# A change to a kernel

A Trainium2 kernel in raw Bass. Each change is traced through the code before it is run; then its result is given, and at the end why.

## The inputs

From the reference program:

~~~python
D_MODEL = 1024
BATCH = 1
SEQ = 512
DEPTH = 2
CHUNK = 64
Q_BLOCK = 128
PLE_DIM = 256
MIX_WIDTH = D_MODEL // 2
POOL_WINDOWS = (2, 4, 8, 16)
POOL_GROUPS = len(POOL_WINDOWS)
POOL_GROUP_DIM = MIX_WIDTH // POOL_GROUPS
CONV_WIDTH = 3
ATTN_HEADS = 4
ATTN_HEAD_DIM = MIX_WIDTH // (2 * ATTN_HEADS)
ATTN_V_DIM = 2 * ATTN_HEAD_DIM
ATTN_QK_WIDTH = ATTN_HEADS * 2 * ATTN_HEAD_DIM
ATTN_V_WIDTH = ATTN_HEADS * ATTN_V_DIM
N_BRANCHES = 3
D_IN = 4 * MIX_WIDTH + 2 * ATTN_QK_WIDTH + ATTN_V_WIDTH + N_BRANCHES * D_MODEL
D_FF = 4 * D_MODEL
EPS = 1e-6
NEG_INF = -1e30
GRID_W = 64
CTX_LEN = 256
N_EVEN = (DEPTH + 1) // 2
N_ODD = DEPTH // 2
N_MOD = 6
D_FF_2 = 4 * D_MODEL
HEAD_DIM = D_MODEL // 16
MLA_HEADS = 8
MLA_NOPE = HEAD_DIM
MLA_ROPE = HEAD_DIM // 2
MLA_V = HEAD_DIM
MLA_Q_LORA = 3 * D_MODEL // 8
MLA_KV_LORA = D_MODEL // 4
GQA_HEADS = 8
GQA_KV_HEADS = 2
GQA_DIM = HEAD_DIM
ATTN_IN = sum(ATTN_PARTS)
MIX_WIDTH_2 = MLA_HEADS * MLA_V + GQA_HEADS * GQA_DIM
def setup_inputs(seed=0):
    out = dict(first_inputs(seed))
    for name, value in second_inputs(seed + 1).items():
        if name != "x":
            out[name + "_2"] = value
    return out
def setup_inputs(seed=0):
    import zlib
    import numpy as np
    out = dict(_drawn_inputs(seed))
    spreads = {}
    factors = {'lam_q1': 4.707,
     'lam_q2': 3.337,
     'norm_ple_g': 3.513,
     'ctx_2': 7.004,
     'norm2_g_2': 8.0,
     'a_q_a_g_2': 8.0,
     'a_w_q_b_2': 5.865,
     'a_kv_a_g_2': 8.0,
     'a_q_norm_g_2': 33.458,
     'a_k_norm_g_2': 32.538,
     'h_f_freq_2': 25.332,
     'final_g_2': 2.736,
     'h_w_in_2': 3.159,
     'h_conv_w_2': 3.365,
     'h_conv_b_2': 8.0,
     'h_f_w1_2': 3.28,
     'h_f_w2_2': 3.31,
     'h_f_b2_2': 3.405,
     'h_f_w3_2': 3.234,
     'h_f_b3_2': 7.055,
     'h_f_w4_2': 3.024,
     'h_skip_2': 8.0,
     'h_w_out_2': 3.19}
    for name, (base, spread) in spreads.items():
        noise = np.random.default_rng([zlib.crc32(name.encode()), seed]).standard_normal(out[name].shape)
        drawn = base * np.exp(spread * noise) if base else spread * noise
        out[name] = jnp.asarray(drawn.astype(out[name].dtype))
    for name, factor in factors.items():
        out[name] = (out[name] * factor).astype(out[name].dtype)
    return out
~~~

## The kernel

This version passes the check below. Parts that the changes do not touch are left out, as marked.

~~~python
import math
from contextlib import ExitStack
import numpy as np
import concourse.bass as bass
from concourse import mybir
F32 = mybir.dt.float32
FR = mybir.dt.float32r
ALU = mybir.AluOpType
ACT = mybir.ActivationFunctionType
AXX = mybir.AxisListType.X
S = 512
D = 1024
NC = 256
EPS = 1e-6
# ... lines 15 to 63 left out
def tables():
    t = np.arange(S)
    row, col = (t // 64).astype(np.float32), (t % 64).astype(np.float32)
# ... lines 67 to 73 left out
    M = [np.concatenate([np.full((64, S), x), table(f, 8)], 0) for f, x in ((np.cos, 1.0), (np.sin, 0.0))]
    M = [np.concatenate([m, np.zeros((32, S))], 0) for m in M]
# ... lines 76 to 155 left out
        both = [piece(B, 0, 128 * k, 1, 128 * (h + x), 64) for k in range(2) for x in range(2)]
# ... lines 157 to 178 left out
        self.value, self.count, self.owner, self.bank, self.place = {}, {}, {}, {}, {}
        self.counted = False
class Lane:
    def __init__(self, name, book, eng=None, sems=None):
        self.name, self.book, self.eng, self.sems = name, book, eng, sems
        self.held, self.ins, self.sig, self.steps = {}, None, None, 0
# ... lines 185 to 187 left out
    def then_inc(self, sem, key, by=1):
        at = SHARED.get(sem, sem)
        if self.eng is None:
            n = self.book.count[at] = self.book.count.get(at, 0) + by
            assert (sem, key) not in self.book.value, (sem, key)
            assert at == sem or self.book.owner.setdefault(at, self.name) == self.name, (sem, key)
            self.book.value[sem, key] = n
        else:
            self.ins.then_inc(self.sems[at], by)
        self.sig = (sem, key)
        return self
    def wait_ge(self, sem, key):
        if self.eng is None:
            return
        n, at = self.book.value[sem, key], SHARED.get(sem, sem)
        if self.held.get(at, 0) < n:
            self.eng.wait_ge(self.sems[at], n)
            self.held[at] = n
    def settle(self):
        if self.sig is None:
            self.steps += 1
            self.then_inc(self.name + "_step", self.steps)
        self.wait_ge(*self.sig)
    def matmul(self, out, w, x, start, stop):
        return self.put(self.eng and self.eng.matmul(out, w, x, start=start, stop=stop, skip_group_check=True))
    def transpose(self, out, in_, ident):
        return self.put(self.eng and self.eng.transpose(out, in_, ident))
    def activation(self, out, in_, func, **kw):
        return self.put(self.eng and self.eng.activation(out, in_, func, **kw))
    def tensor_tensor(self, out, a, b, op):
        return self.put(self.eng and self.eng.tensor_tensor(out, a, b, op))
    def tensor_scalar(self, out, a, s1, s2, op0, op1=None):
        if op1 is None:
            return self.put(self.eng and self.eng.tensor_scalar(out, a, s1, None, op0))
        return self.put(self.eng and self.eng.tensor_scalar(out, a, s1, s2, op0, op1))
    def stt(self, out, a, s, b, op0, op1, **kw):
        return self.put(self.eng and self.eng.scalar_tensor_tensor(out=out, in0=a, scalar=s, in1=b, op0=op0, op1=op1, **kw))
# ... lines 225 to 238 left out
    def take(self, lane, *freed):
        i = self.n % len(self.places)
        for e in self.free[i]:
            lane.wait_ge(*e)
        self.free[i] = freed
        self.n += 1
        return self.places[i]
def allocate(nc, ctx):
    _, NP = param_columns()
    def sb(name, shape, dt=F32):
        return ctx.enter_context(nc.sbuf_tensor(name, shape, dt))
    def twice(name, other, shape):
        first = nc.sbuf_tensor(name, shape, F32)
# ... lines 252 to 255 left out
    for name in ("UH", "UL"):
        first = nc.sbuf_tensor(name + "P", [128, 8 * S], F32)
# ... lines 258 to 260 left out
    FA, FB = twice("FA", "FB", [128, 14336])
    Hs, HB = twice("Hs", "HB", [128, 8, S])
    return dict(
        FA=FA, FB=FB, Hs=Hs, HB=HB, **stream,
        raw=sb("raw", [128, RAWS * RAWN]), wh=sb("wh", [128, PLACES * RAWN], FR),
        wl=sb("wl", [128, PLACES * RAWN], FR),
        RH=sb("RH", [128, 8, S], FR), RL=sb("RL", [128, 8, S], FR),
        SC=sb("SC", [128, 4, 528]), PB=sb("PB", [128, 2304]), PR=sb("PR", [128, NP]),
        CO=sb("CO", [128, sum(CWIDTH)]), ST=sb("ST", [128, 8, 8]), MOD=sb("MOD", [128, 2, 48, 2]),
        RQ=sb("RQ", [128, 36]), MC=sb("MC", [128, 32]), XS=sb("XS", [128, 32]), SH=sb("SH", [128, 8, 2], FR),
        PS=ctx.enter_context(nc.psum_tensor("PS", [128, 8 * 512], F32)))
# ... lines 272 to 277 left out
MUL, ADD, SUB, MAX = ALU.mult, ALU.add, ALU.subtract, ALU.max
# ... lines 279 to 294 left out
    return 2 if (part, M, q, j) in (("up", 3, 0, 1), ("up", 2, 0, 1), ("up", 2, 0, 2), ("dn", 1, 3, 1)) else 1
def build(nc, aps, bufs, ctx, plan, offset):
    at, _ = param_columns()
    Hs, UH, UL, raw, wh, wl, RH, RL, FA, SC, PB, PR, CO, ST, MOD, MC, XS, SH, PS = (bufs[n] for n in (
        "Hs", "UH", "UL", "raw", "wh", "wl", "RH", "RL", "FA", "SC", "PB", "PR", "CO", "ST", "MOD", "MC", "XS", "SH", "PS"))
    FB, HB, RQ, UHP, ULP = bufs["FB"], bufs["HB"], bufs["RQ"], bufs["UHP"], bufs["ULP"]
# ... lines 301 to 312 left out
    ident, ones = co["ident"], co["ones"]
    def col(name, l, j=0, p=128):
        c = at[(name, l)] + j
        return PR[0:p, c:c + 1]
    def ps(key, n=512, p=128, o=0):
        b = book.bank[key] if book.counted else 0
        return PS[0:p, 512 * b + o:512 * b + o + n]
# ... lines 320 to 328 left out
    def scr(key, a=16, b=528, p=128):
        return sc(book.place[key] if book.counted else 0, a, b, p)
# ... lines 331 to 343 left out
    def pair(tag, o, n=128):
        if tag == ("cs",):
            return FB[:, CS + o:CS + o + n], FB[:, CS + 2048 + o:CS + 2048 + o + n]
        if tag == ("ct",):
            return HB[:, o:o + n], HB[:, 2048 + o:2048 + o + n]
        i = index[tag]
        a = (place[i] % PLACES) * RAWN + o
        return (wh[0:plan[i][2], a:a + n], wl[0:plan[i][2], a:a + n])
    SSQ = PB[:, 1792:2304]
    FQ = PB[:, 0:512]
    Z, T = [PB[:, 1024:1536], SSQ, sc(2), sc(3)], [PB[:, 0:512], PB[:, 512:1024]]
    NST = ST[:, 7, 0:4]
# ... lines 356 to 358 left out
    def hid(M, k):
        return R(k) if M == 3 else U(k)
# ... lines 361 to 382 left out
    def x_made(n, k, first=False):
# ... lines 384 to 389 left out
    def h_made(n, k):
        if n == 0:
            return ("ld_x%d" % (k // 2), 0)
        if n in (1, 4):
            return ("h_wo", (n // 3, k))
        if n in (2, 5):
            return ("h_dn", (n // 3, 3, k))
        if n in (3, 6):
            return ("h_pl", (n // 3 - 1, k))
        if n == 7:
            return ("h_aw", k)
        if n == 9:
            return ("h_ho", k)
        return ("h_dn", (2 if n == 8 else 3, 3, k))
# ... lines 404 to 427 left out
    def tensor_program(p):
        spare = list(range(8))
        freed = {b: () for b in range(8)}
        def take(key, *frees, of=range(8), held=False):
            b = next(x for x in spare if x in of)
            spare.remove(b)
            if not held:
                spare.append(b)
            for e in freed[b]:
                p.wait_ge(*e)
            freed[b] = frees
            book.bank[key] = b
            return b
# ... lines 441 to 443 left out
        def three(out, pair_w, pair_x, start, stop):
            (a, b), (x, y) = pair_w, pair_x
            p.matmul(out, a, x, start, False)
            p.matmul(out, a, y, False, False)
            return p.matmul(out, b, x, False, stop)
# ... lines 449 to 494 left out
        def second_x(tag, keys, frees, n):
# ... lines 496 to 498 left out
            for k in range(8):
                for m, key in enumerate(keys):
                    three(ps(key), pair(tag, 256 * k + 128 * m), X(n, k), k == 0, k == 7)
# ... lines 502 to 507 left out
        def shift_products(tag, n):
            take(("ws", n), ("ws", n))
            p.wait_ge("gain", n)
            for m in range(2):
                for k in range(8):
                    for i, w in enumerate(pair(tag, 256 * k + 128 * m)):
                        p.matmul(ps(("ws", n), 2, o=2 * m), w, SH[:, k, :], k == 0 and i == 0, k == 7 and i == 1)
            p.then_inc("sum", ("ws", n))
        def square_sums(n):
            take(("ms", n), ("rs", n) if n < 10 else ("ms", n))
            p.wait_ge("ssq", (n, 6))
            p.wait_ge("h_sq", (n, 7))
            out = ps(("ms", n))
            last = scr(("sq", n, 7))
            for i in range(4):
# ... lines 523 to 534 stand in the diff
                take(("lam", l), ("lam_e", l))
                p.matmul(ps(("lam", l), 2), ones, XS[:, 16 + 6 * l:18 + 6 * l], True, True).then_inc("sum", ("lam", l))
        def filters(c):
            if c in HIDDEN_AT:
                n = HIDDEN_AT[c]
                key = ("hid", n)
# ... lines 541 to 545 left out
                else:
                    p.wait_ge("w23", 0)
                    p.wait_ge("hid", n - 1)
# ... lines 549 to 551 left out
            if c in SPECTRA_AT:
# ... lines 553 to 555 left out
                for f in range(2):
                    for x in range(2):
                        key = ("fs", s, f, x, par)
                        if t4 % 2 == 0:
                            take(key, ("fs_k" if par else "fs_c", (s, f, x)), held=True)
                        p.wait_ge("f_lo", (s, x, t4))
                        three(ps(key), pair(("cs",), 1024 * x + 256 * t4 + 128 * f), taps(x), t4 % 2 == 0, t4 % 2 == 1)
# ... lines 563 to 565 left out
                if t4 == 3:
# ... lines 567 to 569 left out
                    for i in range(4):
                        p.matmul(ps(key, 1, o=i), FQ[:, 128 * i:128 * i + 128], ones[:, 0:1], True, True)
# ... lines 572 to 581 left out
                    p.matmul(ps(key), FB[:, HID + 512 + 128 * t4:HID + 640 + 128 * t4], w, False, True).then_inc("sum", key)
        def mlp(M, n):
            for q in range(4):
                for j in range(4):
                    ks, first = (2 * j, 2 * j + 1), q == 0 and j == 0
                    keys = [("up", M, q, k) for k in ks]
                    frees = [[("r_x" if M < 2 or first else "r_sq", (M, q, k))] for k in ks]
                    if first:
# ... lines 590 to 592 left out
                    if M == 2:
                        filters(8 * q + j)
                for j in range(4):
                    tag = ("dn", M, q, j)
                    p.wait_ge("w_lo", tag)
# ... lines 598 to 603 stand in the diff
        def layer(l):
            n = 3 * l
            for i in range(4):
                ks = (2 * i, 2 * i + 1)
                p.wait_ge("w_lo", ("qk", l, i))
                if i == 0:
                    first_x(("qk", l, 0), [("qk", l, k) for k in ks], [[("qk_x", (l, k))] for k in ks], n)
                    continue
                if i == 1:
                    second_x(("qk", l, 1), [("qk", l, k) for k in ks], [[("qk_x", (l, k))] for k in ks], n)
                    continue
                for m, k in enumerate(ks):
                    key = ("qk", l, k)
                    take(key, ("qk_x", (l, k)))
                    group(key, ps(key), [(pair(("qk", l, i), 256 * t + 128 * m), U(t), u_made(n, t)) for t in range(8)])
                    for x in ((0, 1), (2, 3), (4, 5), (6,))[k - 4]:
                        head_sum(l, x)
            for j in range(2):
                p.wait_ge("w_lo", ("v", l, j))
                for t in range(4):
# ... lines 624 to 626 left out
                    for k in range(4 * j, 4 * j + 4):
                        for e in u_made(n, k):
                            p.wait_ge(*e)
                        three(ps(key), (UH[:, k, 128 * t:128 * t + 128], UL[:, k, 128 * t:128 * t + 128]),
# ... lines 631 to 676 left out
            def out_sum(h):
# ... lines 678 to 680 left out
                p.matmul(ps(key), ones, scr(("osq", l, h)), True, True).then_inc("sum", key)
# ... lines 682 to 769 left out
        def both(tag, key, o, stride=256):
# ... lines 771 to 779 left out
        def turned(key, x, rows, rot, made):
# ... lines 781 to 1014 left out
        def hyena():
            low, high = range(4), range(4, 8)
            def chunk(j):
                tag = ("hw", j)
                keys = [tag + (m,) for m in range(2)]
                if j == 0:
                    first_x(tag, keys, [[("hw_x", (0, m))] for m in range(2)], 8)
                elif j == 3:
                    p.wait_ge("w_lo", tag)
                    for m, key in enumerate(keys):
                        take(key, ("hw", (j, m)), of=(high, low)[m])
                        group(key, ps(key), [(pair(tag, 256 * k + 128 * m), X(8, k), x_made(8, k)) for k in range(8)])
                else:
                    from_x(tag, keys, [[("hw", (j, m))] for m in range(2)], 8, of=low, by_tile=j == 1)
            def signal(s):
                for t4 in range(4):
                    key = ("sg", s, t4)
                    take(key, ("sg_lo", (s, t4)), of=low)
                    for i in range(4):
                        k = 4 * STEPS[s][1] + i
                        e = ("hw_y", 16 + k) if s < 2 else ("vx_g", (s - 2, i))
                        p.wait_ge(*e)
                        p.transpose(ps(key, 128, o=128 * i), by_parity(k)[:, t4 // 2, 128 * (t4 % 2):128 * (t4 % 2) + 128], ident)
                    p.then_inc("sum", key)
# ... lines 1039 to 1093 left out
            chunk(9)
            signal(3)
            spectra(3, 0)
            inverse(2, 1)
            chunk(10)
            chunk(11)
# ... lines 1100 to 1107 left out
            for j in range(2, 4):
                p.wait_ge("w_lo", ("ho", j))
                for m in range(2):
                    key = ("ho", 2 * j + m)
                    take(key, ("h_ho", 2 * j + m))
                    group(key, ps(key), [(pair(("ho", j), 256 * k + 128 * m), R(k), [("ym_lo", k)]) for k in range(8)])
        p.wait_ge("idle", 0)
        idle(10)
        lambdas()
        idle(7)
        for l in range(2):
            layer(l)
        second_attention()
# ... lines 1121 to 1127 stand in the diff
        two = Turns([0, 1])
        def w_hi(tag, ahead=1):
            while done[0] < len(halves_of) and before(halves_of[done[0]]) <= place[index[tag]] + ahead:
                i = halves_of[done[0]]
                t = plan[i][0]
                a.wait_ge("raw%d" % (i % RAWS), t)
# ... lines 1134 to 1140 left out
                a.activation(pair(t, 0, plan[i][3])[0], whole(t), ACT.Copy).then_inc("w_hi", t)
                done[0] += 1
        def early_hi(n, k):
# ... lines 1144 to 1151 left out
            a.activation(X(n, k)[0], Hs[:, k, :], ACT.Copy, scale=gain(n, k)).then_inc("e_hi", (n, k))
        def stream(n, k):
            a.wait_ge(*h_made(n, k))
            if n in LATE or (n in TWICE and (n != 3 or k < 4)):
                early_hi(n, k)
            if k == 0:
                if n in (2, 5):
                    a.wait_ge("r_x", (n // 3, 3, 7))
                elif n in (3, 6):
                    a.wait_ge("sum", ("ms", n - 1))
# ... lines 1162 to 1167 left out
                a.activation(SSQ, Hs[:, 0, :], ACT.Square).then_inc("h_sq", (n, 0))
# ... lines 1169 to 1171 left out
            a.activation(sc(s), Hs[:, k, :], ACT.Square).then_inc("h_sq", (n, k))
        def norm_root(n):
            a.wait_ge("ms", n)
            a.activation(NST, NST, ACT.Sqrt).then_inc("rt", n)
            if n in FIRST:
                w_hi(FIRST[n], 2)
        def norm_hi(n, second=None, shift=None):
            for k in range(8):
# ... lines 1180 to 1188 left out
                if shift is None:
                    a.activation(X(n, k)[0], scr(("u", n, k)), ACT.Copy).then_inc("u_hi", (n, k))
                else:
                    a.activation(X(n, k)[0], scr(("u", n, k)), ACT.Identity, bias=shift(k)).then_inc("u_hi", (n, k))
# ... lines 1193 to 1204 left out
        def filters(c):
            if c in HIDDEN_AT:
# ... lines 1207 to 1212 left out
                a.activation(y, y, ACT.Sin).then_inc("hid", n)
                if n == 2:
                    a.settle()
                    a.activation(FB[:, HID:HID + 512], y, ACT.Copy).then_inc("hid_hi", 0)
            if c in SPECTRA_AT:
                s, t4 = SPECTRA_AT[c]
                if t4 == 1:
                    a.wait_ge("sum", ("fs", s, 1))
                    for f in range(2):
                        if s:
                            a.wait_ge("k_out%d" % f, s - 1)
                        for x in range(2):
                            a.activation(spectrum(f, x)[0], ps(("fs", s, f, x, 0)), ACT.Copy).then_inc("fs_c", (s, f, x))
                if t4 == 3:
                    a.wait_ge("ms", ("fn", s))
# ... lines 1228 to 1230 left out
            if c in TAPS_AT:
# ... lines 1232 to 1234 left out
                if before[0] < 0:
                    a.wait_ge("r_lo", (2, 0, 1))
# ... lines 1237 to 1245 left out
                for x in range(2):
                    a.activation(taps(x)[0], fa(QR + 512 * x, 512), ACT.Copy).then_inc("f_hi", (s, x, t4))
        def mlp(M, n):
            for q in range(4):
                for j in range(4):
                    w_hi(("up", M, q, j), halves_ahead("up", M, q, j))
                    for k in (2 * j, 2 * j + 1):
# ... lines 1253 to 1257 left out
                        else:
                            if q == 0 and j == 0:
# ... lines 1260 to 1262 left out
                                a.activation(x, x, ACT.Relu, bias=ST[:, 5, k:k + 1]).then_inc("r_relu", (M, q, k))
# ... lines 1264 to 1460 left out
        def second_attention():
# ... lines 1462 to 1476 left out
            def latent_hi(m):
                o, w = ((0, 256), (256, 512))[m]
                for i in range(2):
                    a.wait_ge("kv_w", (m, i))
                    a.activation(pairf(768 * i + o, w)[0], scr(("kvw", m, i), 16, 16 + w), ACT.Copy).then_inc("kv_hi", (m, i))
# ... lines 1482 to 1488 left out
            def cq(m):
                a.wait_ge("sum", ("cq", m))
                a.activation(pairf(1536 + 512 * m, 512)[0], ps(("cq", m)), ACT.Copy, scale=col("a_q_a_g_2", 0, m)).then_inc("cq_hi", m)
                a.activation(query_square(("c", m)), ps(("cq", m)), ACT.Square).then_inc("j_sq", ("c", m))
            def gq(k):
                a.wait_ge("sum", ("gq", k))
                a.activation(fat(GQ, k), ps(("gq", k)), ACT.Copy, scale=col("a_q_norm_g_2", 0)).then_inc("a_in", ("gq", k))
# ... lines 1496 to 1538 left out
            def head(h, part):
                if part == 0:
                    w_hi(("hd", h), 0 if h == 1 else 1)
                    for i, (o, w) in enumerate(((0, 256), (256, 512)) if h % 2 == 0 else ()):
# ... lines 1543 to 1546 left out
                        for x in range(2):
                            if h == 2 and i == 0:
                                a.activation(keys(h + x, 64, 96), FA[64:96, KM:KM + 768], ACT.Copy)
                            a.activation(keys(h + x, 0, 64)[:, o:o + w], PSh(("hk", h, i), x, w), ACT.Copy).then_inc("hk", (h + x, i))
                elif part == 1:
# ... lines 1552 to 1554 left out
                    a.activation(queries(h), ps(("hq", h), 512, 96), ACT.Copy).then_inc("hq", h)
# ... lines 1556 to 1563 left out
            def b_exp(i):
# ... lines 1565 to 1573 left out
                a.activation(PB[:, 768 * (i % 3):768 * (i % 3) + 768], PS[:, b:b + 768], ACT.Exp, bias=st[:, 1:2],
                             scale=RQ[:, c:c + 1], accum_out=st[:, 2:3]).then_inc("b_exp", i)
            def b_out(i):
# ... lines 1577 to 1579 left out
                a.activation(fa(PT + 768 * (i % 4), 512), ps(("bt", i, 0)), ACT.Copy).then_inc("b_ev", i)
                if rest_made(i)[0] == "b_ev":
                    a.wait_ge("sum", ("bt", i, 1))
                    a.activation(fa(PT + 768 * (i % 4) + 512, 256), ps(("bt", i, 1), 256), ACT.Copy).then_inc("b_ev", (i, 1))
# ... lines 1584 to 1605 left out
                    stream(7, k)
        def om_hi(i):
            h, q = BLOCKS2[i]
            if h % 2 and q == 3:
                a.wait_ge("sum", ("bv", i))
# ... lines 1611 to 1626 stand in the diff
                book.place[key] = s
                if 8 <= k < 16:
                    a.wait_ge("vx_g", ((k - 8) // 4, k % 4))
                middle = dict(bias=col("h_conv_b_2", 0, k), scale=col("h_conv_w_2", 0, 24 + k))
                if j:
                    a.wait_ge("sum", key)
                    a.activation(sc(s, 8, 520), ps(key), ACT.Copy)
                    a.activation(conv_tile(k), ps(key), ACT.Identity, **middle).then_inc("hw", (j, m))
                else:
                    a.wait_ge("hw_x", (0, m))
                    a.wait_ge("ws", 8)
                    a.activation(sc(s, 8, 520), sc(s, 8, 520), ACT.Identity, bias=ST[:, 5, m:m + 1])
                    a.settle()
                    a.activation(conv_tile(k), sc(s, 8, 520), ACT.Identity, **middle).then_inc("hw", (0, m))
            def signal(s):
                for t4 in range(4):
                    a.wait_ge("sum", ("sg", s, t4))
                    a.wait_ge("sum", ("sv", s - 1, 1, 3) if s else ("dn", 2, 3, 7))
                    a.activation(UH[:, t4, :], ps(("sg", s, t4)), ACT.Copy).then_inc("sg_hi", (s, t4))
            def skip(s):
                od, hf = STEPS[s]
                a.wait_ge("sum", ("sg", s, 3))
                for i in range(4):
                    k = 4 * hf + i
                    a.activation(fat(VV, k), fat(VV, k), ACT.Copy, scale=col("h_skip_2", 0, 8 * od + k)).then_inc("xs", (s, i))
            def butterfly(s, f):
                for x in range(2):
# ... lines 1654 to 1656 left out
                    a.activation(T[x], ps(("sv", s, f, 2 * x)), ACT.Copy).then_inc("bf_c", (s, f, x))
            def products(s, f):
                a.wait_ge("sum", ("iv", s - 1 + f, 1 - f, 3) if (s, f) != (0, 0) else ("dn", 2, 3, 7))
                for i, (e, x) in enumerate((("p_even", Z[1]), ("p_even", Z[3]), ("p_odd", Z[0]), ("p_odd", T[0]))):
                    a.wait_ge(e, (s, f, i % 2))
                    a.activation(UH[:, 4 + i, :], x, ACT.Copy).then_inc("y_hi", (s, f, i))
            def mixed(hf):
                for k in range(4 * hf, 4 * hf + 4):
                    a.wait_ge("vx", (2 + hf, k % 4))
                    a.wait_ge("sum", ("hw", 11, 1))
                    a.activation(RH[:, k, :], fat(VV, k), ACT.Copy).then_inc("ym_hi", k)
            for j in range(3):
                chunk(j)
            signal(0)
            chunk(3)
            butterfly(0, 0)
# ... lines 1673 to 1692 stand in the diff
            chunk(10, (3, 0))
            chunk(11)
            w_hi(("ho", 0))
            mixed(0)
            butterfly(3, 1)
            products(3, 1)
# ... lines 1699 to 1705 left out
        for k in range(4):
            a.dma_start(Hs[:, 2 * k:2 * k + 2, :], xv[:, 2 * k:2 * k + 2, :]).then_inc("ld_x%d" % k, 0, 16)
# ... lines 1708 to 1725 left out
        norm_root(8)
        norm_hi(8, ("hw", 1), lambda k: MOD[:, 1, k, 0:1])
        hyena()
        w_hi(("up", 3, 0, 0))
        norm_root(9)
# ... lines 1731 to 1736 stand in the diff
        def w_lo(tag, ahead=1):
            while done[0] < len(halves_of) and before(halves_of[done[0]]) <= place[index[tag]] + ahead:
                i = halves_of[done[0]]
                t = plan[i][0]
                h, lo = pair(t, 0, plan[i][3])
                v.wait_ge("w_hi", t)
# ... lines 1743 to 1750 stand in the diff
            s = book.place["diag", n] = pairs.take(v, ("sum", ("rsb", n)))
            v.tensor_tensor(sc(s).rearrange("p (a b) -> p a b", a=4),
                            ident.rearrange("p (a b) -> p a b", a=1).to_broadcast([128, 4, 128]),
                            NST.rearrange("p (a b) -> p a b", b=1).to_broadcast([128, 4, 128]), MUL).then_inc("diag", n)
            if n in FIRST:
                w_lo(FIRST[n], 2)
            v.wait_ge("sum", ("rsb", n))
            if n < 10:
                v.tensor_copy(rstd(n), ps(("ms", n))).then_inc("rs", n)
        def early_low(n, k):
            v.wait_ge("e_hi", (n, k))
            h, lo = X(n, k)
            v.stt(lo, Hs[:, k, :], gain(n, k), h.bitcast(F32), MUL, SUB).then_inc("e_lo", (n, k))
        def gains(n):
# ... lines 1765 to 1767 left out
            v.stt(MC[:, 0:8], MOD[:, l, 8 * sec + 8:8 * sec + 16, 0], 1.0, PR[:, c:c + 8], ADD, MUL)
# ... lines 1769 to 1774 left out
        def shift_sums(n):
            v.wait_ge("sum", ("ws", n))
            v.tensor_copy(ST[:, 4, 0:4], ps(("ws", n), 4))
            v.settle()
            v.tensor_tensor(ST[:, 5, 0:2], ST[:, 4, 0:4:2], ST[:, 4, 1:4:2], ADD).then_inc("ws", n)
        def norm_low(n, k, shift=None):
            h, lo = X(n, k)
            v.wait_ge("u_hi", (n, k))
            if shift is None:
                v.tensor_tensor(lo, scr(("u", n, k)), h.bitcast(F32), SUB).then_inc("u_lo", (n, k))
            else:
                v.stt(lo, scr(("u", n, k)), shift(k), h.bitcast(F32), ADD, SUB).then_inc("u_lo", (n, k))
        def norm(n):
# ... lines 1788 to 1793 left out
            for k in range(8):
                v.wait_ge(*h_made(n, k))
                s = book.place["u", n, k] = pairs.take(v, *u_made(n, k))
                v.stt(sc(s), Hs[:, k, :], gain(n, k), SSQ, MUL, MUL).then_inc("u_w", (n, k))
# ... lines 1798 to 1801 left out
        def add_h(event, key, src, k, gate=None):
            if gate is None:
                v.tensor_tensor(Hs[:, k, :], src, Hs[:, k, :], ADD).then_inc(event, key)
            else:
                v.stt(Hs[:, k, :], src, gate, Hs[:, k, :], MUL, ADD).then_inc(event, key)
# ... lines 1807 to 1820 left out
        def phase(n):
# ... lines 1822 to 1825 left out
            v.wait_ge("sum", ("hid", n))
            v.tensor_scalar(y, ps(("hid", n), 512, r), col("h_f_b%d_2" % (n + 1), 0, 0, r), col("h_f_freq_2", 0, n, r),
                            ADD, MUL).then_inc("hid_y", n)
# ... lines 1829 to 1857 left out
        def filters(c):
# ... lines 1859 to 1863 left out
            if c in SPECTRA_AT and SPECTRA_AT[c][1] == 3:
# ... lines 1865 to 1874 left out
                v.tensor_scalar(root(s), ps(("fn", s), 4), 0.5, EPS, MUL, ADD).then_inc("ms", ("fn", s))
# ... lines 1876 to 1918 left out
                        v.tensor_tensor(lo, x, h.bitcast(F32), SUB).then_inc("r_lo", (M, q, k))
# ... lines 1920 to 1947 left out
        def layer(l):
# ... lines 1949 to 2060 left out
            def combine(i):
# ... lines 2062 to 2072 left out
                v.stt(a, a, st[:, 3:4], b, MUL, ADD).then_inc("p_cmb", (l, i))
            def yc_low(h):
                v.wait_ge("yc_hi", (l, h))
                v.tensor_tensor(RL[:, h, :], fat(LQ, h), RH[:, h, :].bitcast(F32), SUB).then_inc("yc_lo", (l, h))
            def mixed_low(k):
                v.wait_ge("mm_hi", (l, k))
                v.stt(UL[:, k, :], fat(LM, k), 0.5, UH[:, k, :].bitcast(F32), MUL, SUB).then_inc("mm_lo", (l, k))
# ... lines 2080 to 2082 left out
            def fill(f, head=None):
                br, j = divmod(f, 4)
                w_lo(("g", l, br, j), 1 if head != 3 else 2)
                if head is not None:
                    w = scr(("osq", l, head))
                    v.wait_ge("sum", ("oms", l, head))
                    v.tensor_scalar(w, ps(("oms", l, head)), 1.0 / 128, EPS, MUL, ADD).then_inc("o_ms", (l, head))
                if br < 2:
                    w_lo(("bo", l, br, j))
                    for k in (2 * j, 2 * j + 1):
# ... lines 2093 to 2095 left out
                        v.stt(fat(LM, k) if br == 0 else g, g, 1.0, ps(("bo", l, br, k)), ADD, MUL).then_inc("bo_v", (l, br, k))
                if head is not None:
# ... lines 2098 to 2100 left out
                    v.stt(fat(LQ, head), fat(LQ, head), subg, w, MUL, MUL).then_inc("o_n", (l, head))
# ... lines 2102 to 2133 left out
            for j in range(4):
                if j < 3:
                    w_lo(("ao", l, j), 2)
                for k in (2 * j, 2 * j + 1):
                    v.wait_ge("sum", ("ao", l, k))
                    v.wait_ge("g_t", (l, 2, k))
                    v.stt(fat(LG, k), fat(LG, k), 1.0, ps(("ao", l, k)), ADD, MUL).then_inc("ao_v", (l, k))
# ... lines 2141 to 2167 left out
            for j in range(4):
# ... lines 2169 to 2180 left out
                for k in (2 * j, 2 * j + 1):
                    x = scr(("pg", l, k))
                    v.wait_ge("g_t", (l, "pg", k))
                    v.wait_ge("sum", ("pr", l, k))
                    v.tensor_tensor(x, ps(("pr", l, k)), x, MUL).then_inc("pr_v", (l, k))
                    v.settle()
                    v.wait_ge("h_dn", (l, 3, k))
                    v.tensor_tensor(Hs[:, k, :], Hs[:, k, :], x, ADD).then_inc("h_pl", (l, k))
                    if l == 0 and 1 <= k < 5:
# ... lines 2190 to 2196 stand in the diff
                    early_low(3, k)
        def context_mean():
            c = at[("norm1_g_2", 0)]
            v.wait_ge("sum", ("ctx",))
            v.tensor_scalar(fa(PT + 2048, 256), ps(("ctx",), NC), 1.0 / D, EPS, MUL, ADD).then_inc("ms", "ctx")
            v.wait_ge("modb", 0)
            v.stt(MC[:, 8:16], MOD[:, 0, 8:16, 1], 1.0, PR[:, c:c + 8], ADD, MUL)
        def context_norm():
# ... lines 2205 to 2208 left out
            for k in range(8):
                x = fa(PT + NC * k, NC)
                v.stt(x, x, MC[:, 8 + k:9 + k], r, MUL, MUL).then_inc("c_w", k)
        def context_low():
            for k in range(8):
                h, lo = C(k)
                v.wait_ge("c_hi", k)
                v.stt(lo, fa(PT + NC * k, NC), MOD[:, 0, k, 1:2], h.bitcast(F32), ADD, SUB).then_inc("c_lo", k)
        def second_attention():
            turns = Turns([0, 1])
            cos_sin = {"G": (fa(TG, 512), fa(TG + 512, 512)), "M": (fa(TM, 512, 96), fa(TM + 512, 512, 96))}
            def job_mean(key, out, width, count):
                v.wait_ge("sum", ("jb",) + key)
                v.tensor_scalar(out, ps(("jb",) + key, width), 1.0 / count, EPS, MUL, ADD).then_inc("j_ms", key)
            def latent(m):
# ... lines 2224 to 2229 left out
                for i in range(2):
                    s = book.place["kvw", m, i] = pairs.take(v, ("kv_lo", (m, i)))
                    v.stt(sc(s, 16, 16 + w), fa(PT + 768 * i + o, w), col("a_kv_a_g_2", 0, i), r, MUL, MUL).then_inc("kv_w", (m, i))
                for i in range(2):
                    h, lo = pairf(768 * i + o, w)
                    v.wait_ge("kv_hi", (m, i))
                    v.tensor_tensor(lo, scr(("kvw", m, i), 16, 16 + w), h.bitcast(F32), SUB).then_inc("kv_lo", (m, i))
            def head_mean(m):
                job_mean(("k", m), job_tile(("k", m))[0], JOB["k", m][2], 64)
            def head_norm(m):
# ... lines 2240 to 2250 left out
                v.stt(x, x, col("a_k_norm_g_2", 0), r, MUL, MUL).then_inc("j_x", ("k", m))
            def cq_low(m):
# ... lines 2253 to 2255 left out
                v.stt(lo, ps(("cq", m)), col("a_q_a_g_2", 0, m), h.bitcast(F32), MUL, SUB).then_inc("cq_lo", m)
            def query_means():
# ... lines 2258 to 2260 left out
                v.tensor_scalar(RQ[:, 32:36], ps(("rq",), 4, o=32), 1.0 / 384, EPS, MUL, ADD).then_inc("rq_ms", 0)
# ... lines 2262 to 2380 left out
        def hyena():
            v.wait_ge("u_lo", (8, 7))
            v.memset(SC[:, 0:2, 520:528], 0.0).then_inc("pads", 0)
            def chunk(j, between=None, turned=None):
                if j in (6, 8):
                    products_low(*between)
                if turned is None:
                    w_lo(("hw", j))
                for m in range(2):
                    if m and turned is not None:
                        signal(turned)
                    if m and between is not None and j not in (6, 8):
                        products_low(*between)
                    if m and turned is not None:
                        w_lo(("hw", j))
                    k = 2 * ((j + 8) % 12) + m
                    x, y = book.place["hw", j, m] if book.counted else 0, conv_tile(k)
                    if j == 0:
                        v.wait_ge("sum", ("hw", 0, m))
                        v.tensor_tensor(sc(x, 8, 520), ps(("hw", 0, m)), SSQ, MUL).then_inc("hw_x", (0, m))
                    v.wait_ge("hw", (j, m))
                    v.stt(y, sc(x, 7, 519), col("h_conv_w_2", 0, k), y, MUL, ADD)
                    v.settle()
                    v.stt(y, sc(x, 9, 521), col("h_conv_w_2", 0, 48 + k), y, MUL, ADD).then_inc("hw_y", k)
            def signal(s):
                for t4 in range(4):
                    v.wait_ge("sg_hi", (s, t4))
                    v.tensor_tensor(UL[:, t4, :], ps(("sg", s, t4)), UH[:, t4, :].bitcast(F32), SUB).then_inc("sg_lo", (s, t4))
            def products(s, f):
                even0, odd0, even1, odd1 = (ps(("sv", s, f, i)) for i in range(4))
                k0, k1, k2, k3 = (fat(XX, i) for i in range(4))
                before = (s - 1 + f, 1 - f)
                if before[0] >= 0:
                    gated(*before, range(2))
                for x in range(2):
                    even, odd = ps(("sv", s, f, 2 * x)), ps(("sv", s, f, 2 * x + 1))
                    v.wait_ge("bf_c", (s, f, x))
                    v.wait_ge("sum", ("sv", s, f, 2 * x + 1))
                    v.tensor_tensor(even, *((T[x], odd) if x == 0 else (odd, T[x])), SUB)
                    v.tensor_tensor(odd, T[x], odd, ADD)
                if before[0] >= 0:
                    gated(*before, range(2, 4))
                if (s, f) == (3, 0):
                    w_lo(("hw", 9), 2)
                v.wait_ge("k_in", (s, f))
                if before[0] >= 0:
                    v.wait_ge("y_lo_g", before + (0,))
                v.settle()
                v.tensor_tensor(Z[0], odd0, k0, MUL)
                v.tensor_tensor(Z[1], odd1, k1, MUL).then_inc("z_m", (s, f, 0))
                v.tensor_tensor(Z[2], even0, k2, MUL)
                v.tensor_tensor(Z[3], even1, k3, MUL).then_inc("z_m", (s, f, 1))
                v.tensor_tensor(T[0], odd0, k1, MUL)
                v.tensor_tensor(odd1, odd1, k0, MUL)
                v.tensor_tensor(T[1], even0, k3, MUL)
                v.tensor_tensor(even1, even1, k2, MUL).then_inc("m_t", (s, f))
                v.settle()
                v.tensor_tensor(T[0], T[0], odd1, ADD)
                v.tensor_tensor(T[1], T[1], even1, ADD).then_inc("z1", (s, f))
                for x in range(2):
                    v.wait_ge("z_r", (s, f, x))
                v.tensor_tensor(Z[1], Z[0], Z[2], ADD).then_inc("p_even", (s, f, 0))
                v.settle()
                v.tensor_tensor(Z[3], T[0], T[1], SUB).then_inc("p_even", (s, f, 1))
                v.tensor_tensor(Z[0], Z[0], Z[2], SUB).then_inc("p_odd", (s, f, 0))
                v.tensor_tensor(T[0], T[0], T[1], ADD).then_inc("p_odd", (s, f, 1))
# ... lines 2447 to 2469 left out
            def mixed_low(k):
                v.wait_ge("ym_hi", k)
                v.tensor_tensor(RL[:, k, :], fat(VV, k), RH[:, k, :].bitcast(F32), SUB).then_inc("ym_lo", k)
# ... lines 2473 to 2509 left out
        v.memset(RL[:, 7, :].bitcast(F32), 1.0).then_inc("idle", 0)
# ... lines 2511 to 2531 left out
        hyena()
        w_lo(("up", 3, 0, 0))
        shift_sums(9)
        norm(9)
# ... lines 2536 to 2542 stand in the diff
        def square_sum(n):
            for k in range(1, 7):
                g.wait_ge("h_sq", (n, k))
                if k > 1:
                    g.settle()
                g.tensor_tensor(SSQ, SSQ, scr(("sq", n, k)), ADD).then_inc("ssq", (n, k))
        def norm_low(n):
            for k in (1, 3, 5, 7):
                g.wait_ge("u_hi", (n, k))
                g.tensor_tensor(UL[:, k, :], scr(("u", n, k)), UH[:, k, :].bitcast(F32), SUB).then_inc("u_lo_g", (n, k))
        def ropes():
            def turned(key, x, table, made):
# ... lines 2555 to 2558 left out
            turned(("kr",), fa(KM + 256, 512, 96), fa(TM, 512, 96), ("a_in", ("kr", 1)))
            turned(("gk",), fa(KG + 256, 512), fa(TG, 512), ("j_x", ("k", 1)))
            for k in range(4):
                turned(("q", k), fat(GQ, k), fa(TG, 512), ("a_in", ("gq", k)))
            for h in range(8):
                turned(("h", h), queries(h), fa(TM, 512, 96), ("hq", h))
# ... lines 2565 to 2610 left out
        def products(s, f):
            for x in range(2):
                g.wait_ge("z_m", (s, f, x))
                g.tensor_tensor(Z[2 * x], Z[2 * x], Z[2 * x + 1], SUB).then_inc("z_r", (s, f, x))
        def layer(l):
            norm_low(3 * l)
            for k in range(8):
                g.wait_ge("bo_v", (l, 1, k))
                g.tensor_tensor(fat(LM, k), fat(LM, k), scr(("gate", l, 1, k)), ADD).then_inc("mg", (l, k))
# ... lines 2620 to 2630 left out
            for t4 in range(4):
                filters(s, t4)
        square_sum(8)
        for s in range(4):
            for f in range(2):
# ... lines 2636 to 2641 stand in the diff
            for c, i in MODS_AT[M].items():
                q, j = divmod(c + 1, 8)
                where[("up", M, q, j) if j < 4 else ("dn", M, q, j - 4)] = (M, i)
        def weights(r):
# ... lines 2646 to 2668 left out
        def filter_loads(c):
# ... lines 2670 to 2672 left out
            if c in WEIGHTS_AT:
# ... lines 2674 to 2676 left out
                else:
                    s.wait_ge("sum", ("hid", 0))
# ... lines 2679 to 2701 left out
        for r, x in enumerate(plan):
# ... lines 2703 to 2716 left out
            if tag == ("hw", 2):
                s.wait_ge("h_dn", (2, 3, 7))
                s.dma_start(aps["spill"], Hs[:, :, :].rearrange("p a b -> p (a b)")).then_inc("spill", 0, 16)
            for t, i, f in ((("hw", 4), 0, 0), (("hw", 7), 0, 1), (("hw", 8), 1, 0), (("hw", 9), 1, 1), (("hw", 10), 2, 0), (("hw", 11), 2, 1),
                            (("ho", 0), 3, 0), (("ho", 1), 3, 1)):
                if tag == t:
                    spectrum_load(i, f)
            if tag == ("ho", 3):
                s.wait_ge("sum", ("iv", 3, 1, 3))
                for i, (k, n) in enumerate(((0, 2), (2, 6))):
# ... lines 2727 to 2736 stand in the diff
        program(Lane(name, book))
    book.counted = True
    sems = {n: ctx.enter_context(nc.semaphore("s_" + n)) for n in book.count}
    block = ctx.enter_context(nc.Block())
    @block.sync
# ... lines 2742 to 2755 left out
def kernel(**inputs):
# ... lines 2757 to 2762 left out
    def tiles(a):
# ... lines 2764 to 2793 left out
    both = _np.concatenate([x["c_2"][0], x["c_ctx_2"].reshape(-1)])
# ... lines 2795 to 2826 left out
~~~

## The check

Each version is built for the chip and then run in the instruction-level simulator with its race detector on. The run must end, and the outputs must be finite and agree with the reference within bounds. A version can fail by a data race, a semaphore race, a deadlock, NaN or inf, wrong values, a read of memory that it has not written, or a refusal by the build. The simulator fills memory that was never written with NaN and refuses most reads of bytes that still belong to an earlier tile.

## Change 1, to the kernel above

~~~diff
--- before.py
+++ after.py
@@ -523,12 +523,24 @@
                 p.matmul(out[:, i:i + 1], SSQ[:, 128 * i:128 * i + 128], ones[:, 0:1], True, False)
                 p.matmul(out[:, i:i + 1], last[:, 128 * i:128 * i + 128], ones[:, 0:1], False, True)
             p.then_inc("sum", ("ms", n))
+        def last_sums(tiles):
+            first = 0 in tiles
+            if first:
+                take(("ms", 10), ("ms", 10), held=True)
+                p.wait_ge("ssq", (10, 6))
+            else:
+                p.wait_ge("h_sq", (10, 7))
+            x = SSQ if first else scr(("sq", 10, 7))
+            for i in range(4):
+                o = i if first else 4 + i
+                p.matmul(ps(("ms", 10), 1, o=o), x[:, 128 * i:128 * i + 128], ones[:, 0:1], True, True)
+            p.then_inc("sum", ("ms", 10, 0) if first else ("ms", 10))
         def spread(n):
             p.wait_ge("diag", n)
             p.matmul(ps(("ms", n)), ones, scr(("diag", n)), True, True).then_inc("sum", ("rsb", n))
-        def idle(n):
+        def idle(n, key=None):
             for _ in range(n):
-                p.matmul(PS[:, 3584:4096], RL[:, 7, 0:128], RL[:, 7, :], True, True)
+                p.matmul(ps(key) if key else PS[:, 3584:4096], RL[:, 7, 0:128], RL[:, 7, :], True, True)
         def lambdas():
             for l in range(2):
                 p.wait_ge("lam_z", l)
@@ -598,6 +610,14 @@
                     for m in range(2):
                         key = ("dn", M, q, 2 * j + m)
                         take(key, ("h_dn", (M, q, 2 * j + m)))
+                        if (M, q, j, m) == (3, 3, 3, 1):
+                            for k in range(8):
+                                p.wait_ge("r_lo", (M, q, k))
+                                three(ps(key), pair(tag, 256 * k + 128 * m), hid(M, k), k == 0, k == 7)
+                                if k == 5:
+                                    last_sums(range(7))
+                            p.then_inc("sum", key)
+                            continue
                         group(key, ps(key), [(pair(tag, 256 * k + 128 * m), hid(M, k), [("r_lo", (M, q, k))]) for k in range(8)])
                     if M == 2:
                         filters(8 * q + 4 + j)
@@ -1121,7 +1141,10 @@
         mlp(2, 7)
         hyena()
         mlp(3, 9)
-        square_sums(10)
+        take(("idle",))
+        idle(4, ("idle",))
+        last_sums((7,))
+        idle(3, ("idle",))
         spread(10)
     def scalar_program(a):
         done = [0]
@@ -1611,16 +1634,19 @@
                 a.activation(UH[:, h // 2, :], ps(("bo2", h // 2)), ACT.Copy).then_inc("om_hi", h // 2)
         def hyena():
             conv = Turns([0, 1], ("pads", 0))
-            def chunk(j, between=None):
+            def chunk(j, between=None, turned=None):
                 w_hi(("hw", j))
                 if j == 0:
                     a.wait_ge("sum", ("fn", 3))
                     for f in range(2):
                         a.wait_ge("k_out%d" % f, 3)
                 tile(j, 0)
-                if between is not None:
+                if between is not None and turned is None:
                     products(*between)
                 tile(j, 1)
+                if turned is not None:
+                    signal(turned)
+                    products(*between)
             def tile(j, m):
                 key, k = ("hw", j, m), 2 * ((j + 8) % 12) + m
                 s = conv.take(a, ("hw_y", k))
@@ -1673,20 +1699,17 @@
             skip(0)
             chunk(4, (0, 0))
             butterfly(0, 1)
-            chunk(5, (0, 1))
-            signal(1)
+            chunk(5, (0, 1), turned=1)
             butterfly(1, 0)
             skip(1)
             chunk(6, (1, 0))
             butterfly(1, 1)
-            chunk(7, (1, 1))
-            signal(2)
+            chunk(7, (1, 1), turned=2)
             butterfly(2, 0)
             skip(2)
             chunk(8, (2, 0))
             butterfly(2, 1)
-            chunk(9, (2, 1))
-            signal(3)
+            chunk(9, (2, 1), turned=3)
             w_hi(("hw", 9), 2)
             butterfly(3, 0)
             skip(3)
@@ -1731,6 +1754,13 @@
         norm_hi(9, ("up", 3, 0, 1), lambda k: MOD[:, 1, 24 + k, 0:1])
         mlp(3, 9)
         norm_root(10)
+        for k in (6, 7):
+            a.wait_ge(*h_made(10, k))
+            if k == 6:
+                a.settle()
+            a.activation(Hs[:, k, :], Hs[:, k, :], ACT.Copy, scale=col("final_g_2", None, k)).then_inc("fin_g", k)
+        a.wait_ge("sum", ("rsb", 10))
+        a.activation(SSQ, ps(("ms", 10)), ACT.Copy).then_inc("fin_r", 0)
     def vector_program(v):
         done = [0]
         pairs = Turns([2, 3])
@@ -1743,8 +1773,15 @@
                 v.tensor_tensor(lo, whole(t), h.bitcast(F32), SUB).then_inc("w_lo", t)
                 done[0] += 1
         def rstd_h(n):
-            v.wait_ge("sum", ("ms", n))
-            v.tensor_scalar(NST, ps(("ms", n), 4), 1.0 / D, EPS, MUL, ADD).then_inc("ms", n)
+            if n == 10:
+                v.wait_ge("sum", ("ms", n, 0))
+                v.tensor_scalar(ST[:, 4, 0:4], ps(("ms", n), 4), 1.0 / D, EPS, MUL, ADD)
+                v.settle()
+                v.wait_ge("sum", ("ms", n))
+                v.stt(NST, ps(("ms", n), 4, o=4), 1.0 / D, ST[:, 4, 0:4], MUL, ADD).then_inc("ms", n)
+            else:
+                v.wait_ge("sum", ("ms", n))
+                v.tensor_scalar(NST, ps(("ms", n), 4), 1.0 / D, EPS, MUL, ADD).then_inc("ms", n)
             v.wait_ge("rt", n)
             v.reciprocal(NST, NST)
             v.settle()
@@ -2190,7 +2227,7 @@
                         early_low(3, k - 1)
                 if l == 1 and j == 1:
                     context_mean()
-                if l == 1 and j == 3:
+                if l == 1 and j == 2:
                     context_low()
             if l == 0:
                 for k in range(4, 8):
@@ -2536,7 +2573,7 @@
         mlp(3, 9)
         rstd_h(10)
         v.settle()
-        for k in range(8):
+        for k in range(6):
             v.wait_ge(*h_made(10, k))
             v.stt(Hs[:, k, :], Hs[:, k, :], col("final_g_2", None, k), ps(("ms", 10)), MUL, MUL).then_inc("out", k)
     def gpsimd_program(g):
@@ -2636,6 +2673,10 @@
                 products(s, f)
         square_sum(9)
         square_sum(10)
+        g.wait_ge("fin_r", 0)
+        for k in (6, 7):
+            g.wait_ge("fin_g", k)
+            g.tensor_tensor(Hs[:, k, :], Hs[:, k, :], SSQ, MUL).then_inc("out_g", k)
     def sync_program(s):
         where = {}
         for M in range(2):
@@ -2727,10 +2768,13 @@
                     s.dma_start(Hs[:, k:k + n, :].rearrange("p a b -> p (a b)"), aps["spill"][:, S * k:S * (k + n)]).then_inc(
                         "unspill%d" % i, 0, 16)
         outv = aps["out"].rearrange("(k p) s -> p k s", p=128)
-        for k in range(8):
-            s.wait_ge("out", k)
+        for k in (0, 1, 6, 2, 3, 4, 7, 5):
+            if k < 6:
+                s.wait_ge("out", k)
+            else:
+                s.wait_ge("out_g", k)
             s.dma_start(outv[:, k, :], Hs[:, k, :]).then_inc("st_out", k, 16)
-        s.wait_ge("st_out", 7)
+        s.wait_ge("st_out", 5)
     programs = [("pe", tensor_program), ("act", scalar_program), ("dve", vector_program), ("pool", gpsimd_program),
                 ("sp", sync_program)]
     for name, program in programs:
~~~

### Trace

1. Hunks in order.
- PE: `last_sums` replaces `square_sums(10)`. It puts columns 0-3 and 4-7 in a held ("ms", 10) bank. `idle` gains a key.
- PE `mlp`: the last "dn" group is unrolled, with `last_sums(range(7))` after k=5.
- PE tail: idle bank, 4 idles, `last_sums((7,))`, 3 idles.
- ACT hyena: `chunk` gains `turned`; signals 1, 2, 3 move before the products.
- ACT tail: scales Hs tiles 6 and 7 and copies the spread bank into SSQ.
- DVE: `rstd_h(10)` in two parts through ST[:, 4, 0:4]; `context_low` moves from j=3 to j=2; the output loop shrinks to six tiles.
- Pool: multiplies tiles 6 and 7. SP: new store order and final wait.

2. Banks. `take` removes the front spare bank and appends it unless held. Name the bank of ("up",3,3,7) A and those of ("dn",3,3,0..6) B to H. Then ("dn",3,3,7) takes A, the eighth-last. `last_sums` takes B, waits h_dn (3,3,0), and holds it. `take(("idle",))` gets C and waits h_dn (3,3,1). Is A touched while DVE still adds it? No: idles write C and sums write B. A `start=True` in B clears bits in B only (the Trainium skill, PSUM: the zero region is one 2 KiB bank), so the open group in A keeps its sum between k=5 and k=6.

3. Unrolled group. For k=0..7, PE waits r_lo (3,3,k) and calls `three` with start at k=0 and stop at 7. The products go k=5, eight sum matmuls' first four, then k=6, k=7. `then_inc("sum", key)` follows k=7, so it sits on the right matmul. `continue` skips only `group` for this key.

4. Can the wait `("ssq", (10, 6))` inside the group deadlock? It needs h_sq (10,6), which needs h_dn (3,3,6), which needs sum of ("dn",3,3,6), issued before this group. It does not need tile 7: `square_sum` on Pool increments (10,6) after k=6. The scratch slots for squares 1 to 6 are released by lines left out in `stream`; nothing printed makes them need tile 7.

5. Values. The first part sums SSQ, which at (10,6) holds squares 0..6, into columns 0-3. The second takes `scr(("sq", 10, 7))` into columns 4-7 after h_sq (10,7). DVE forms a/D + EPS in ST row 4, settles, then `stt` makes b/D + that. This equals the old mean. Each column is one matmul with start and stop true, so no accumulation crosses columns. One PSUM input and one SBUF input are legal.

6. ST row 4 was used by `shift_sums(9)` on DVE; ACT reads row 5 as a bias. Row 4 is free. After `tensor_scalar` without an increment, `settle` adds a dve_step and waits, so the read is ordered.

7. Does PE write bank B while DVE reads it? DVE reads columns 0-3 after sum ("ms",10,0) and, by program order, after h_dn (3,3,7). PE writes columns 4-7 after h_sq (10,7), which follows h_dn (3,3,7) through ACT. No semaphore orders the two. The bytes are disjoint, so no value is lost by overlap of addresses; the Trainium skill (PSUM) calls same bank and quadrant at once a collision. In time, the four-column read is DVE's next instruction, while PE must first let ACT square 512 columns. An actual meeting is unlikely but not excluded.

8. `spread(10)` then overwrites B columns 0-511. It waits "diag" 10, which comes after DVE's reads of both halves and the reciprocal. Ordered.

9. After rsb 10, ACT copies B into SSQ while DVE reads B in its `stt` loop. That is two readers in one bank with no order. No bytes race, but the same page counts reads against reads as a collision on silicon. This stays as a doubt about whether the check observes such a pair.

10. SSQ as output of ACT: its last readers are the PE matmuls of step 5, earlier in PE order than the one incrementing rsb 10. Pool's adds ended before them. Pool then waits fin_r before reading SSQ. Closed.

11. Hs 6 and 7. ACT waits h_made (10,6) = h_dn (3,3,6), settles on its last signal ("rt", 10), and scales in place, so its square reads are over. Tile 7 waits h_dn (3,3,7). DVE now stops at k=5. Pool waits fin_g 6 and 7, multiplies, increments out_g. The result is h·g·r, as before. Operands are all SBUF on Pool, legal.

12. Stores. Order 0,1,6,2,3,4,7,5; tiles below 6 wait out, 6 and 7 wait out_g. `st_out` counts 16..128 in issue order, key 5 is now last at 128, and the final wait names 5. A full total means all have landed. Closed.

13. ACT chunk 5: tile (5,0), tile (5,1), `signal(1)`, `products(0,1)`. PE `signal(1)` needs hw_y 16+k up to 23, made by chunks 0-3 since 2*((3+8)%12)+1 = 23. DVE `chunk(turned)` does m=0, signal, `products_low`, `w_lo`, m=1. DVE signal waits sg_hi, which ACT gives after tile (5,1). Tile (5,1) needs sum hw (5,1) and the conv slot freed by hw_y of tile (4,1), done in DVE chunk 4. No circle there.

14. Chunk 9: does tile (9,1) need the late `w_lo(("hw", 9))`? Both tiles share one tag, and DVE itself needs tile (9,0) before that call; `ahead=1` at chunk 8 supplies hw 9. The printed PE order is chunk 9, signal 3, spectra (3,0), inverse (2,1). So sg (3) never waits y_hi (2,1). Chunk 7 has the same shape, though its PE lines are left out.

15. UH halves: signal writes 0..3 after sum ("sv", s-1, 1, 3), so it cannot overtake the spectra that read them. Products write 4..7 behind `iv`: for (2,1) that is ("iv",2,0,3). Both waits moved with their writes. `conv_tile` keeps its own vx_g wait for k=8..15, e.g. k=11 at tile (9,1).

16. `context_low` at j=2: it waits c_hi k, made by ACT after c_w from `context_norm`. The call of `context_norm` and ACT's order are in left-out lines. `context_mean` is at j=1; a norm at or before j=2 fits, and no printed line contradicts it. Not decided here.

17. Weighing. No printed line shows a deadlock or wrong value. The riskiest new access is PE's write to columns 4-7 beside DVE's read of 0-3, closed for bytes by `o = i if first else 4 + i`; the bank overlap, and the two readers in step 9, stay open. Unseen context ordering comes next. Forecast: the version should pass, with a bank conflict as the likeliest failure.

Verdict before the run: it passes the check (chance of passing: 66 in 100).

### Result

The version failed with a data race.

~~~text
PsumBankConflict: PSUM bank conflict (core 0): PE WRITE(PS) and the earlier DVE READ(PS) both use PSUM bank 2, partitions 0-31, and nothing orders them: the earlier instruction is DVE instruction #2545 and engine PE is only synchronized with DVE instructions through #2544.
Prior Instruction I-25325 : DVE TensorScalarPtr out=[dt.float32@ST_set+32:[[64, 128], [1, 4]]] in=[dt.float32@PS_set+1024:[[4096, 128], [1, 4]], 0.0009765625, 0.000001] op0=AluOpType.mult reverse0=False op1=AluOpType.add reverse1=False apply_transpose=False is_tensor_scalar_addr=False is_scalar_tensor_tensor=False is_tensor_tensor_scan=False negate_second_output=False  update:S[s_dve_step]++1
Current Instruction I-16732 :  PE Matmult wait:S[s_squares]>=124 out=[dt.float32@PS_set+1028:[[4096, 128], [1, 1]]] in=[dt.float32@CO_set+128:[[672, 128], [1, 1]], dt.float32@SC_set+16:[[2112, 128], [1, 128]]] start_tensor_calc=True stop_tensor_calc=True tile_size=(128, 128) tile_position=(0, 0) 
~~~

## Trying a fix

Step 7 found it: PE I-16732 writes column 4 (1028 = 1024 + 4) of bank 2, released by s_squares, while unfinished DVE #2545, I-25325, reads columns 0-3 (PS_set+1024). PE needs that read's completion. Step 9's unordered ACT and DVE readers are the same slip, mended too.

~~~diff
--- before.py
+++ after.py
@@ -531,4 +531,5 @@
             else:
                 p.wait_ge("h_sq", (10, 7))
+                p.wait_ge("ms", (10, 0))
             x = SSQ if first else scr(("sq", 10, 7))
             for i in range(4):
@@ -1776,5 +1777,5 @@
             if n == 10:
                 v.wait_ge("sum", ("ms", n, 0))
-                v.tensor_scalar(ST[:, 4, 0:4], ps(("ms", n), 4), 1.0 / D, EPS, MUL, ADD)
+                v.tensor_scalar(ST[:, 4, 0:4], ps(("ms", n), 4), 1.0 / D, EPS, MUL, ADD).then_inc("ms", (n, 0))
                 v.settle()
                 v.wait_ge("sum", ("ms", n))
@@ -2574,4 +2575,5 @@
         rstd_h(10)
         v.settle()
+        v.wait_ge("fin_r", 0)
         for k in range(6):
             v.wait_ge(*h_made(10, k))
~~~

The read's own increment now releases PE's second sums; it needs only the first sums and the finished "dn" group, both earlier on PE, so no circle forms. DVE's output loop starts after ACT's copy, whose waits DVE has already fed. All printed "ms" increments belong to DVE, and both passes count alike. The unseen sharing of "ms" and the order around the moved context_low remain the main risks. Chance of passing: 88 in 100.

The patched version passed the check.

The run confirms that the patched version passes the check; it was not run on a chip. The patch cures both pairs, though no run tested the `fin_r` wait alone. "unfinished DVE #2545" overstates the message: it says "nothing orders them", not that the read was still running. The `fin_r` wait gives up any overlap of DVE's `stt` loop with ACT's scaling of tiles 6 and 7 and its copy. A second spread product in another bank, read by ACT alone, would not need that wait.

## Why change 1 failed

The deciding rule is per bank and quadrant, not per address: the Trainium skill's PSUM page counts any two engines there at once, readers included, as a collision. Before the change `square_sums(10)` signalled once, after all its columns, and DVE alone read the bank.

The chip does not arbitrate: status 1004, bad reads. Here the short read probably ends while ACT still squares tile 7 (not run). ACT's copy beside DVE's `stt` loop was likely to overlap (not run).

The trace in hindsight. Step 7 reached the exact pair and wrote "No semaphore orders the two", then leaned on duration: "An actual meeting is unlikely but not excluded". Its own chain puts h_dn (3,3,7) before both accesses, which orders neither against the other. That absence was enough to forecast a failure.

Step 9 found a second unordered pair and left it as "a doubt about whether the check observes such a pair", after saying rightly that the page counts two such readers as a collision. No run shows whether the check would have reported this pair.

Step 17 then said the new write was "closed for bytes by `o = i if first else 4 + i`", which closes nothing under a per-bank rule, and ranked an open conflict below a pass. The bank walk in step 2 and the ordering of `spread(10)` in step 8 hold.

To carry over. When a change splits a PSUM result so that one engine reads the first part while another still has a part to write, or adds a reader on a second engine, require separate banks, separate quadrants of the bank, or something that orders the one access after the other, such as a semaphore. Disjoint columns and expected timing do not order them.
